# A change to a kernel

A Trainium2 kernel in raw Bass for eight cores. Each change is traced through the code before it is run; then its result is given, and at the end why.

## The inputs

From the reference program:

~~~python
D_MODEL = 2048
BATCH = 4
SEQ = 2048
DEPTH = 1
DEC_BATCH = 128
DEC_SEQ = 4
PAST_LEN = 16384
D_MIX = D_MODEL
D_POOL = D_MIX // 2
D_SSM = D_MIX - D_POOL
POOL_WINDOWS = (2, 4, 8, 16)
N_POOL_GROUPS = len(POOL_WINDOWS)
POOL_GROUP_DIM = D_POOL // N_POOL_GROUPS
POOL_BUF = max(POOL_WINDOWS) - 1
SSM_GROUP_CH = 16
N_SSM_GROUPS = D_SSM // SSM_GROUP_CH
SSM_STATE = 64
N_MEM = 256
N_XHEADS = 4
XHEAD_DIM = D_MODEL // N_XHEADS
D_FF = 5632
CONV_W = 3
CONV_BUF = CONV_W - 1
ALPHA = (2.0 * DEPTH) ** 0.25
BETA = (8.0 * DEPTH) ** -0.25
LN_EPS = 1e-5
~~~

The reference program's inputs, by name, type and shape, before any split over the cores:

~~~text
x_prompt: float32 [4, 2048, 2048]
x_sample: float32 [128, 4, 2048]
mem_prompt: float32 [4, 256, 2048]
state_pool: float32 [1, 128, 15, 1024]
state_ssm_re: float32 [1, 128, 64, 64]
state_ssm_im: float32 [1, 128, 64, 64]
state_conv: float32 [1, 128, 2, 5632]
cache_mem_k: float32 [1, 128, 256, 4, 512]
cache_mem_v: float32 [1, 128, 256, 4, 512]
w_in: float32 [1, 2048, 2048]
w_pool: float32 [1, 4, 256, 256]
pool_scale: float32 [1, 1024]
lambda_re: float32 [1, 64, 64]
lambda_im: float32 [1, 64, 64]
log_step: float32 [1, 64]
b_re: float32 [1, 64, 64, 16]
b_im: float32 [1, 64, 64, 16]
c_re: float32 [1, 64, 16, 64]
c_im: float32 [1, 64, 16, 64]
d_skip: float32 [1, 1024]
w_glu: float32 [1, 1024, 1024]
b_glu: float32 [1, 1024]
w_out: float32 [1, 2048, 2048]
ln1_g: float32 [1, 2048]
ln1_b: float32 [1, 2048]
w_q: float32 [1, 2048, 2048]
w_k: float32 [1, 2048, 2048]
w_v: float32 [1, 2048, 2048]
w_o: float32 [1, 2048, 2048]
ln2_g: float32 [1, 2048]
ln2_b: float32 [1, 2048]
w_gate: float32 [1, 2048, 5632]
w_up: float32 [1, 2048, 5632]
conv_w: float32 [1, 3, 5632]
conv_b: float32 [1, 5632]
w_down: float32 [1, 5632, 2048]
ln3_g: float32 [1, 2048]
ln3_b: float32 [1, 2048]
~~~

## The kernel

This version passes the check below. Parts that the changes do not touch are left out, as marked.

~~~python
import numpy as np
import contextlib
import concourse.bass as bass
import concourse.mybir as mybir
from concourse.bass_utils import run_bass_kernel_spmd
F32 = mybir.dt.float32
BF16 = mybir.dt.bfloat16
AF = mybir.ActivationFunctionType
ALU = mybir.AluOpType
AX = mybir.AxisListType
NCORES = 8
D = 2048
KC = 16
# ... lines 14 to 18 left out
FC = 44
# ... lines 20 to 22 left out
NOWN = 1024
NSMP = 64
NCOL = NOWN + 2 + NSMP
C_SMP = NOWN + 2
ALPHA = 2.0 ** 0.25
EPS = 1e-5
# ... lines 29 to 34 stand in the diff
MR = 81
ZR = MR + 1
NPW = 48
NGRP = 6
F0 = (0, 4, 12, 20, 28, 36, FC)
SCALE = float(HD) ** -0.5
POOL_M = (1, 3, 5)
# ... lines 42 to 44 left out
OFF_AT = 69760
OFF_UUP = 100352
OFF_BT = 104640
# ... lines 48 to 54 left out
OFF_LNT = 196896
OFF_MISC = 198656
OFF_PARAM = 211712
WS_SLOT = 8192
# ... lines 59 to 69 left out
    def up(self, name, key, by=1):
        s = self.sem(name)
        self.count[name] += by
        self.table[name, key] = self.count[name]
        return s, by
    def dma(self, name, key):
        return self.up(name, key, 16)
    def at(self, name, key):
        return self.sem(name), (1 if self.known is None else self.known[name, key])
# ... lines 79 to 86 left out
        self.bank, self.before, self.after, self.level, self.turn = [], [], [], {}, 0
    def new(self, bank=None, drains=1):
        if bank is None:
            bank, self.turn = self.turn % 6, self.turn + 1
        self.bank.append(bank)
        self.before.append(self.level.get(bank, 0))
        self.level[bank] = self.before[-1] + drains
        self.after.append(self.level[bank])
        return len(self.bank) - 1
def build_program(nc, sig, io):
    def din(name, shape):
        io["ins"][name] = nc.dram_tensor(name, list(shape), F32, kind="ExternalInput").ap()
        return io["ins"][name]
    def dout(name, shape):
        return nc.dram_tensor(name, list(shape), F32, kind="ExternalOutput").ap()
    def sb(name, shape, dt, off):
        nbytes = int(np.prod(shape[1:])) * (2 if dt == BF16 else 4)
        assert off % 32 == 0 and off + nbytes <= SB_END, (name, off, nbytes)
        return nc.alloc_sbuf_tensor_at(name, list(shape), dt, offset=SB_BASE + off).ap()
# ... lines 106 to 122 left out
    xr = din("xr", [128, KC, NCOL])
# ... lines 124 to 130 left out
    w_o = din("w_o", [8, 128, KC, 256])
    kTs = din("kTs", [16, 128, KC, NMEM])
    vs = din("vs", [16, 128, 2, D])
    w_gate = din("w_gate", [22, 128, KC, 256])
    w_up = din("w_up", [22, 128, KC, 256])
    w_down = din("w_down", [NGRP, 8, 128, 8, 256])
# ... lines 137 to 147 left out
    yT = dout("yT", [128, KC, NCOL])
# ... lines 149 to 201 left out
    SP = sb("SP", [128, 32, 2, K1], F32, 161792)
# ... lines 203 to 212 left out
    TMP = [sb("TMP%d" % par, [128, 2, 128], F32, o + 1024 * par) for par in range(2)]
# ... lines 214 to 219 stand in the diff
    LNT = [sb("LNT%d" % i, [128, NCOL], F32, OFF_LNT + i * 4384) for i in range(3)]
    ONES = sb("ONES", [128, 128], F32, OFF_PARAM)
    GB = [sb("GB%d" % i, [128, 2, KC], F32, OFF_PARAM + 512 + 128 * i) for i in range(3)]
    GBA = [sb("GBA%d" % i, [128, 2, KC], F32, OFF_LNT + 13152 + 128 * i) for i in range(2)]
    KT = sb("KT", [128, KC, NMEM], BF16, OFF_XT)
    VV = sb("VV", [128, 2, D], BF16, OFF_XT + 8192)
# ... lines 226 to 232 stand in the diff
    o = OFF_XT
    GE = [sb("GE%d" % i, [128, NCOL], F32, o + 4384 * i) for i in range(2)]; o += 8768
    CA = sb("CA", [128, C_SMP], F32, o); o += 4128
# ... lines 236 to 242 left out
    UE = [sb("UE%d" % i, [128, NCOL], BF16, OFF_XT + 20288 + 2208 * (i + 1)) for i in range(2)]
    ACTG = [sb("ACTG%d" % i, [128, 8, NCOL], BF16, OFF_BT + 17440 * i) for i in range(2)]
    tiles = Tiles()
# ... lines 246 to 273 left out
    t_z = {(m, hf): tiles.new(B_BF + hf, drains=1 + 2 * hf) for m in range(8) for hf in range(2)}
    t_glu = [[tiles.new() for _ in BLOCKS] for _ in range(8)]
    t_out, t_kv = [], {}
    for b in range(8):
# ... lines 278 to 286 stand in the diff
    t_q = [[tiles.new() for _ in BLOCKS] for _ in range(16)]
    att = [(128, 128 * t, h, None) for t in range(8) for h in range(NH)]
    att += [(2, 1024, h, None) for h in range(NH)] + [(4, None, h, q) for q in range(16) for h in range(NH)]
    NA = len(att)
    t_s, t_pt, t_o = {}, {}, {}
    for i in range(NA + 2):
        if i < NA:
            t_s[i] = tiles.new(drains=2)
        if 0 <= i - 1 < NA:
# ... lines 296 to 317 stand in the diff
        return PS[b] if b < 6 else PSBF[b - 6]
    def full(t):
        return sig.sem("tile_full"), t + 1
    def fill(t):
        assert sig.up("tile_full", t)[1] == 1 and sig.count["tile_full"] == t + 1, t
        return sig.sem("tile_full"), 1
    def free(t):
        return sig.sem("bank%d_drained" % tiles.bank[t]), before[t]
    def drain(t):
        return sig.up("bank%d_drained" % tiles.bank[t], t)
    def drained(t, n=None):
        v = tiles.after[t] if n is None else before[t] + n
# ... lines 330 to 340 stand in the diff
        w_free[key] = last_in.get(slot)
        last_in[slot] = last_tile
        w_view[key] = buf[:, 0:kcw * ncols].rearrange("p (k n) -> p k n", n=ncols)
# ... lines 344 to 348 left out
    for b in range(8):
        plan_load("main", j, ("out", b), KC, 256, t_out[2 * b + 1][2]); j += 1
        plan_load("main", j, ("k", b), KC, 256, t_kv["k", b]); j += 1
    for k in KV_REST:
# ... lines 353 to 372 stand in the diff
    sc_view = lambda v: v.rearrange("p s c -> p (s c)")
    smp_iq = lambda v: v.rearrange("p (i q) -> p q i", q=16)
    def pe_program(pe):
        for src, half, s8 in U_ORDER:
# ... lines 377 to 396 left out
        for src, i in TR_ORDER:
# ... lines 398 to 512 left out
        for m in range(8):
            for hf in range(2):
                t = t_z[m, hf]
                pe.wait_ge(*free(t))
                for jj in range(8):
                    ins = pe.transpose(out=bank(t)[:, jj * ZR:jj * ZR + MR],
# ... lines 519 to 533 stand in the diff
                            ins.then_inc(*fill(t))
# ... lines 535 to 538 left out
        def memory_block(kind, b):
            W, t = w_view[kind, b], t_kv[kind, b]
# ... lines 541 to 547 left out
            ins.then_inc(*fill(t))
        for b in range(8):
            linear("out", KC, 2 * b + 2, ABT, t_out, first=2 * b)
# ... lines 551 to 581 stand in the diff
        pe.wait_ge(*drained(t_q[15][2]))
        for i in range(NA + 2):
            if i < NA:
# ... lines 585 to 606 left out
            if 0 <= i - 2 < NA:
# ... lines 608 to 614 left out
                for dc in range(4):
                    for mt in range(2):
                        ins = pe.matmul(out=bank(t)[:, dc * 128:dc * 128 + n], lhsT=V[:, mt, (4 * h + dc) * 128:(4 * h + dc + 1) * 128],
# ... lines 618 to 631 stand in the diff
                    for t in grid:
                        pe.wait_ge(*free(t))
                    for kc in range(KC):
                        for t, (c0, c1) in zip(grid, BLOCKS):
                            ins = pe.matmul(out=bank(t)[:, 0:c1 - c0], lhsT=W[:, kc, (f % 2) * 128:(f % 2) * 128 + 128],
                                            rhs=AT[:, kc, c0:c1], start=(kc == 0), stop=(kc == KC - 1))
                            if kc == KC - 1:
                                ins.then_inc(*fill(t))
        def down(gi):
            nf = n_f(gi)
            pe.wait_ge(*sig.at("act_g", F0[gi + 1] - 1))
            for mo in range(16):
                W = w_view["d", gi, mo // 2]
# ... lines 645 to 648 left out
                for fl in range(nf):
                    for t, (c0, c1) in zip(t_dn[gi, mo], BLOCKS):
                        ins = pe.matmul(out=bank(t)[:, 0:c1 - c0], lhsT=W[:, fl, (mo % 2) * 128:(mo % 2) * 128 + 128],
# ... lines 652 to 663 stand in the diff
        return eng.tensor_copy(out=out, in_=src)
    def tr_copies(eng, me):
        eng.wait_ge(*sig.at("table_step", "last_y"))
        for n, (src, i) in enumerate(TR_ORDER):
# ... lines 668 to 677 left out
    def act_program(act):
# ... lines 679 to 686 left out
        for src, half, s8 in U_ORDER:
# ... lines 688 to 757 left out
        for mo in range(8):
            for t, (c0, c1) in zip(t_glu[mo], BLOCKS):
                act.wait_ge(*full(t))
                if n >= 2:
                    act.wait_ge(*sig.at("glu_mul", n - 2))
# ... lines 763 to 797 stand in the diff
            act.wait_ge(*full(t))
            act.activation(out=STG[kind, b], in_=v, func=AF.Copy).then_inc(*drain(t))
# ... lines 800 to 816 stand in the diff
        for i in range(NA + 2):
            if i < NA:
# ... lines 819 to 838 left out
        for f in range(FC):
            ta, tb, tc = t_g[f]
            ge, ue = GE[f % 2], UE[f % 2]
            act.wait_ge(*full(ta))
            if f >= 2:
                act.wait_ge(*sig.at("conv_t", (f - 2, "w0")))
            act.activation(out=ge[:, 0:364], in_=bank(ta)[:, 0:364], func=AF.Copy).then_inc(*drain(ta))
            act.wait_ge(*full(tb))
            act.activation(out=ge[:, 364:728], in_=bank(tb)[:, 0:364], func=AF.Copy).then_inc(*drain(tb))
            act.wait_ge(*full(tc))
            act.activation(out=ge[:, 728:C_SMP], in_=bank(tc)[:, 0:C_SMP - 728], func=AF.Copy).then_inc(*drain(tc))
            act.wait_ge(*full(t_up[f][0]))
            if f >= 2:
                act.wait_ge(*sig.at("act_g", f - 2))
            act.activation(out=ue[:, 0:364], in_=bank(t_up[f][0])[:, 0:364], func=AF.Copy).then_inc(*drain(t_up[f][0]))
            act.wait_ge(*drained(tc, 1))
            act.activation(out=ge[:, 896:C_SMP:65], in_=ge[:, 896:C_SMP:65], func=AF.Copy, scale=FL[:, 0:1]).then_inc(*sig.up("ge_halo", f))
            act.activation(out=PCV[:, f, :], in_=ge[:, 960:C_SMP:65], func=AF.Copy).then_inc(*sig.up("pcv_done", f))
            act.wait_ge(*drained(tc))
            act.activation(out=SCV[:, f, :, :], in_=GS[:, :, 4:6], func=AF.Copy).then_inc(*sig.up("scv_done", f))
# ... lines 859 to 865 left out
            if f >= 1:
                act.wait_ge(*sig.at("act_g", f - 1))
            act.activation(out=SL[:, 0:C_SMP], in_=CA, func=AF.Silu).then_inc(*sig.up("silu", (f, 0)))
# ... lines 869 to 875 stand in the diff
            k = key or step_n[0]
# ... lines 877 to 879 left out
        tt = lambda out, a, b, op: dve.tensor_tensor(out=out, in0=a, in1=b, op=op)
# ... lines 881 to 906 left out
        step(dve.reciprocal(out=sm["den"], in_=sm["den"]))
# ... lines 908 to 1006 left out
        def t_mats(q):
            for par in range(2):
# ... lines 1009 to 1015 left out
                for gi in range(2):
                    g = 2 * (2 * q + gi) + par
                    ins = dve.scalar_tensor_tensor(out=TDO[q % 2][par][:, gi, 0:128], in0=IDB, scalar=DSK[:, g:g + 1],
# ... lines 1019 to 1038 left out
        for mo in range(8):
            for t, (c0, c1) in zip(t_glu[mo], BLOCKS):
                dve.wait_ge(*drained(t))
                if n == 0:
                    dve.wait_ge(*drained(t_z[7, 0]))
                    dve.wait_ge(*drained(t_z[7, 1]))
# ... lines 1045 to 1093 stand in the diff
                t, S_ = t_s[i], SM[i % 4]
                dve.wait_ge(*full(t))
                dve.reduce_max(out=S_[0:n, 0:1], in_=bank(t)[0:n, 0:NMEM], axis=AX.X).then_inc(*drain(t))
# ... lines 1097 to 1102 left out
            if 0 <= i - 1 < NA:
# ... lines 1104 to 1106 left out
                if i - 1 >= 4:
# ... lines 1108 to 1115 stand in the diff
        def conv(gi):
            for f in range(F0[gi], F0[gi + 1]):
                tc = t_g[f][2]
                ge, ue = GE[f % 2], UE[f % 2]
                dve.wait_ge(*full(tc))
                dve.wait_ge(*drained(tc, 1))
                if f >= 1:
                    dve.wait_ge(*sig.at("conv_as", f - 1))
                if f == 0:
                    dve.wait_ge(*sig.at("conv_hist", 0))
                dve.tensor_copy(out=GS[:, :, 0:2], in_=SCV[:, f, :, :])
                dve.tensor_copy(out=GS[:, :, 2:6], in_=smp_iq(bank(tc)[:, 298:362])).then_inc(*drain(tc))
                if f >= 2:
                    dve.wait_ge(*sig.at("act_g", f - 2))
                for t, (c0, c1) in list(zip(t_up[f], BLOCKS))[1:]:
                    dve.wait_ge(*full(t))
                    dve.tensor_copy(out=ue[:, c0:c1], in_=bank(t)[:, 0:c1 - c0]).then_inc(*drain(t))
                w0, w1 = CW[:, f, 0:1], CW[:, f, 1:2]
                dve.wait_ge(*sig.at("conv_a", f))
                dve.wait_ge(*sig.at("ge_halo", f))
                pair = lambda v, a, n: v[:, a:a + 2 * n].rearrange("p (s k) -> p s k", k=n)
                stt(CA[:, 64:896], ge[:, 0:832], w1, CA[:, 64:896])
                stt(CA[:, 0:64], ge[:, 961:1025], w1, CA[:, 0:64])
                ca_end = pair(CA, 896, 65)[:, :, 1:65]
                stt(ca_end, pair(ge, 832, 65)[:, :, 0:64], w1, ca_end).then_inc(*sig.up("conv_t", (f, "w1")))
                dve.wait_ge(*sig.at("conv_t", (f, "w1")))
                stt(CA[:, 128:896], ge[:, 0:768], w0, CA[:, 128:896])
                ca_two = pair(CA, 0, 64)
                stt(ca_two, pair(ge, 896, 65)[:, :, 0:64], w0, ca_two)
                stt(ca_end, pair(ge, 768, 64), w0, ca_end).then_inc(*sig.up("conv_t", (f, "w0")))
                dve.wait_ge(*sig.at("conv_as", f))
                dve.wait_ge(*drained(tc))
                stt(AS, GS[:, :, 1:5], w1, AS).then_inc(*sig.up("conv_t", (f, "s1")))
                dve.wait_ge(*sig.at("conv_t", (f, "s1")))
                stt(AS, GS[:, :, 0:4], w0, AS).then_inc(*sig.up("conv_t", (f, "s0")))
                dve.wait_ge(*sig.at("silu", (f, 1)))
                dve.wait_ge(*drained(t_up[f][0]))
                dve.wait_ge(*drained(t_up[f][2]))
# ... lines 1154 to 1159 stand in the diff
                    dve.wait_ge(*full(t))
# ... lines 1161 to 1180 stand in the diff
        for st in range(m // 2 + 1):
# ... lines 1182 to 1201 left out
        tt = lambda out, a, b, op: eng.tensor_tensor(out=out, in0=a, in1=b, op=op)
        own = SBF[:, ri, gs, 1:65].rearrange("p g (b k) -> p g b k", k=16)
        loc = SP[:, gs, ri, 64:128].rearrange("p g (b k) -> p g b k", k=16)
        last, x1, x2 = SP[:, gs, ri, 62], C[0][:, :, 0, 0], C[1][:, :, 0, 0]
# ... lines 1206 to 1219 left out
        eng.tensor_copy(out=own[:, :, :, 0], in_=HB[:, 4:8, ri, gs].rearrange("p b g -> p g b"))
        tt(own[:, :, :, 1:16], C[0], loc[:, :, :, 0:15], ALU.add).then_inc(*sig.up(name, gr))
    def pool_program(pool):
        def load(key, src):
            if w_free[key] is not None:
                pool.wait_ge(*full(w_free[key]))
            pool.dma_start(out=w_view[key], in_=src, max_dma_last_dim=8192).then_inc(*sig.dma(w_slot[key], key))
        tt = lambda out, a, b, op: pool.tensor_tensor(out=out, in0=a, in1=b, op=op)
# ... lines 1228 to 1296 left out
        def hstep(ins, key=None):
# ... lines 1298 to 1330 left out
        for k in range(4):
            load(*order[k])
            if k == 0:
                pool.dma_start(out=MT, in_=memT, max_dma_last_dim=8192).then_inc(*sig.dma("mem", 0))
        for i in range(2):
# ... lines 1336 to 1355 stand in the diff
            load(("q", b), w_q[b])
# ... lines 1357 to 1390 stand in the diff
        sp.dma_start(out=MV, in_=mvals).then_inc(*sig.dma("mv", 0))
        for n in ("bre", "bim", "cre", "cim"):
            sp.dma_start(out=sm[n], in_=ssm_in[n]).then_inc(*sig.dma("ld_" + n, 0))
        sp.dma_start(out=ONES, in_=ones_d).then_inc(*sig.dma("ones", 0))
        sp.dma_start(out=DSK, in_=dskT).then_inc(*sig.dma("dsk", 0))
        sp.dma_start(out=PSC, in_=pscale).then_inc(*sig.dma("psc", 0))
        sp.dma_start(out=BG, in_=b_glu).then_inc(*sig.dma("bglu", 0))
# ... lines 1398 to 1403 left out
        sp.dma_start(out=INVC, in_=invc).then_inc(*sig.dma("invc", 0))
        sp.wait_ge(*full(t_tr["o", 7]))
        sp.dma_start(out=PH, in_=poolT).then_inc(*sig.dma("hist", 0))
        sp.wait_ge(*sig.at("es_rolled", 7))
        sp.dma_start(out=s_pool, in_=PH).then_inc(*sig.dma("spool", 0))
        sp.wait_ge(*sig.at("pps", 7))
        sp.dma_start(out=p_pool, in_=PPS).then_inc(*sig.dma("ppool", 0))
        sp.wait_ge(*sig.at("pt_done", 7))
        sp.dma_start(out=H0, in_=h0_d).then_inc(*sig.dma("h0", 0))
        sp.wait_ge(*sig.at("hb", (1, 8)))
        sp.dma_start(out=p_ssm, in_=HB[:, 8, :, :]).then_inc(*sig.dma("p_ssm", 0))
        sp.wait_ge(*sig.at("h0_step", "out"))
        sp.dma_start(out=s_ssm, in_=H0).then_inc(*sig.dma("s_ssm", 0))
# ... lines 1417 to 1419 left out
        for kind, b in [("k", b) for b in range(8)] + KV_REST:
# ... lines 1421 to 1425 left out
        sp.dma_start(out=CW, in_=convw).then_inc(*sig.dma("cw", 0))
        sp.dma_start(out=FL, in_=flag).then_inc(*sig.dma("fl", 0))
        sp.dma_start(out=SCV, in_=convT).then_inc(*sig.dma("conv_hist", 0))
        sp.wait_ge(*sig.at("pcv_done", FC - 1))
# ... lines 1430 to 1438 stand in the diff
        @block.tensor
        def _(e):
            pe_program(e)
        @block.scalar
        def _(e):
# ... lines 1444 to 1478 left out
    sp = inp["state_pool"][0, 16 * c:16 * c + 16]
# ... lines 1480 to 1534 left out
    xr = _cols(own, xs, halo)
# ... lines 1536 to 1560 left out
    sh["w_gate"] = _tile_w(inp["w_gate"][0], 256)
    sh["w_up"] = _tile_w(inp["w_up"][0], 256)
    wd = inp["w_down"][0].reshape(FC, 128, 8, 256)
    wdp = np.zeros((NGRP, 8, 128, 8, 256), np.float32)
    for gi in range(NGRP):
# ... lines 1566 to 1581 left out
        sig = Signals(nc, stack, known)
# ... lines 1583 to 1586 left out
        _, _, counts = build_once(None)
        nc, ins, _ = build_once(counts)
# ... lines 1589 to 1592 left out
    nc, ins = build()
# ... lines 1594 to 1619 left out
        yT = o["yT"].transpose(1, 0, 2).reshape(D, NCOL)
# ... lines 1621 to 1638 left out
~~~

## The check

Each version is built for the chip and then run in the instruction-level simulator with its race detector on. The run must end, and the outputs must be finite and agree with the reference within bounds. A version can fail by a data race, a semaphore race, a deadlock, NaN or inf, wrong values, a read of memory that it has not written, or a refusal by the build. The simulator fills memory that was never written with NaN and refuses most reads of bytes that still belong to an earlier tile. The race detector takes semaphore waits and drains, with what follows from them, as order. Queue order serves between TensorE's matmuls and transposes, except in the row-tile case below; on another engine it does not order a compute instruction's write after an earlier compute instruction's read, whatever the distance. It also counts as data races, when nothing orders them, two engines on one PSUM bank and 32-partition quadrant, reads included; two matmuls from different row tiles of one tiling mode into one bank and quadrant; and two Pool instructions in which different Q7 cores both read or both write the same 16 partitions, the cores being counted from each operand's start partition. A wait on an engine's compute instruction covers its earlier compute instructions. Most reads of SBUF or PSUM bytes last written under another tensor's name are refused, padding included.

## Change 1, to the kernel above

~~~diff
--- before.py
+++ after.py
@@ -29,6 +29,7 @@
 BLOCKS = ((0, 364), (364, 728), (728, NCOL))
 SB_BASE = 16640
 SB_END = 212736
+PARTS = (((0, 3),), ((0, 2), (2, 3)), ((0, 2), (2, 3)))
 TWO_PI_LO = 6.283185
 MAGIC = 12582912.0
 K1 = 144
@@ -214,6 +215,8 @@
     Z2 = sb("Z2", [MR, 8, 16, 8, CH], BF16, 161792)
     ZT = sb("ZT", [128, 8, NCOL], BF16, OFF_AT)
     WS = [sb("ws%d" % i, [128, WS_SLOT // 2], BF16, OFF_WS + i * WS_SLOT) for i in range(4)]
+    WBT = [sb("wbt%d" % i, [128, WS_SLOT // 2], BF16, OFF_BT + i * WS_SLOT) for i in range(4)]
+    WAT = [sb("wat%d" % i, [128, WS_SLOT // 2], BF16, OFF_AT + i * WS_SLOT) for i in range(4)]
     RT = sb("RT", [128, KC, NCOL], F32, OFF_RT)
     AT = sb("AT", [128, KC, NCOL], BF16, OFF_AT)
     BT = sb("BTt", [128, KC, NCOL], BF16, OFF_BT)
@@ -226,7 +229,7 @@
     MT = sb("MT", [128, KC, NMEM], BF16, OFF_MT)
     STG = {}
     for i in range(16):
-        STG["kv"[i // 8], i % 8] = sb("STG%d" % i, [128, 2, 256], F32, OFF_AT + 2048 * i if i < 8 else OFF_BT + 2048 * (i - 8))
+        STG["kv"[i // 8], i % 8] = sb("STG%d" % i, [128, 2, 256], F32, OFF_AT + 2048 * i if i < 8 else OFF_BT + 18496 + 2048 * (i - 8))
     QT, OT = BT, AT
     PB = [sb("PB%d" % i, [128, 2, 256], BF16, OFF_LNT + 1024 * i) for i in range(4)]
     SM = [sb("SM%d" % i, [128, 8], F32, OFF_LNT + 4096 + 32 * i) for i in range(4)]
@@ -278,9 +281,13 @@
         t_out += [[tiles.new() for _ in BLOCKS] for _ in range(2)]
         t_kv["k", b] = tiles.new(drains=2)
     t_ln = {}
-    def plan_ln(i):
-        t_ln[i] = ([tiles.new(drains=2) for _ in BLOCKS], [tiles.new() for _ in BLOCKS])
-    plan_ln(0)
+    def cols(i, p):
+        b0, b1 = PARTS[i][p]
+        return BLOCKS[b0][0], BLOCKS[b1 - 1][1]
+    def plan_ln(i, p):
+        b0, b1 = PARTS[i][p]
+        t_ln[i, p] = ([tiles.new(drains=2) for _ in range(b0, b1)], [tiles.new() for _ in range(b0, b1)])
+    plan_ln(0, 0)
     KV_REST = [("v", b) for b in range(8)]
     for k in KV_REST:
         t_kv[k] = tiles.new(drains=2)
@@ -296,22 +303,38 @@
             t_pt[i - 1] = tiles.new(B_BF + (i - 1) % 2)
         if 0 <= i - 2 < NA:
             t_o[i - 2] = tiles.new()
-    t_wo = [[tiles.new() for _ in BLOCKS] for _ in range(16)]
-    plan_ln(1)
+    def plan_parts(i, grid):
+        for p, (b0, b1) in enumerate(PARTS[i]):
+            for mo in range(16):
+                for b in range(b0, b1):
+                    grid[mo][b] = tiles.new()
+                if p == 1 and mo == 1:
+                    plan_ln(i, 0)
+        plan_ln(i, 1)
+    t_wo = [[None] * 3 for _ in range(16)]
+    plan_parts(1, t_wo)
     t_g, t_up, t_dn = {}, {}, {}
     def n_f(gi):
         return F0[gi + 1] - F0[gi]
-    def plan_gu(gi):
-        for f in range(F0[gi], F0[gi + 1]):
+    def plan_gu(fs):
+        for f in fs:
             t_g[f] = (tiles.new(), tiles.new(), tiles.new(drains=2))
             t_up[f] = [tiles.new() for _ in BLOCKS]
-    plan_gu(0)
-    for gi in range(NGRP):
-        if gi + 1 < NGRP:
-            plan_gu(gi + 1)
+    t_g[0], t_up[0], t_g[1] = [None] * 3, [None] * 3, [None] * 3
+    FIRST = ((t_g[0], "g", 0), (t_up[0], "u", 0), (t_g[1], "g", 1))
+    for b0, b1 in PARTS[1]:
+        for grid, kind, f in FIRST:
+            for b in range(b0, b1):
+                grid[b] = tiles.new(drains=2 if kind == "g" and b == 2 else 1)
+    t_up[1] = [tiles.new() for _ in BLOCKS]
+    plan_gu(range(2, F0[1]))
+    for gi in range(NGRP - 2):
+        plan_gu(range(F0[gi + 1], F0[gi + 2]))
         for mo in range(16):
             t_dn[gi, mo] = [tiles.new() for _ in BLOCKS]
-    plan_ln(2)
+    plan_gu(range(F0[NGRP - 1], FC))
+    t_last = [[None] * 3 for _ in range(16)]
+    plan_parts(2, t_last)
     before = tiles.before
     def bank(t):
         b = tiles.bank[t]
@@ -330,11 +353,15 @@
         return sig.sem("bank%d_drained" % tiles.bank[t]), v
     w_slot, w_free, w_view, last_in = {}, {}, {}, {}
     def plan_load(ring, i, key, kcw, ncols, last_tile):
-        slot = {"main": i % 4, "gu": i % 3, "dn": "3" + "ab"[i % 2], "ip": "p%d" % (i % 2)}[ring]
+        slot = {"main": i % 4, "gu": i % 3, "dn": "3" + "ab"[i % 2], "ip": "p%d" % (i % 2), "bt": "bt%d" % i, "last": "l%d" % i}[ring]
         if ring == "dn":
             buf = WS[3][:, 2048 * (i % 2):2048 * (i % 2) + 2048]
         elif ring == "ip":
             buf = WIP[i % 2].rearrange("p k n -> p (k n)")
+        elif ring == "bt":
+            buf = WBT[i - 4]
+        elif ring == "last":
+            buf = (WS[i // 2] if i < 8 else WAT[i // 2 - 4])[:, 2048 * (i % 2):2048 * (i % 2) + 2048]
         else:
             buf = WS[slot]
         w_slot[key] = "ws%s_loaded" % slot
@@ -353,20 +380,30 @@
         plan_load("main", j, k, KC, 256, t_kv[k]); j += 1
     for b in range(8):
         plan_load("main", j, ("q", b), KC, 256, t_q[2 * b + 1][2]); j += 1
+    for b in range(4, 8):
+        last_in["bt%d" % b] = t_s[NA - 1]
     for q in range(16):
         i_last = 36 + 4 * q + 3
         plan_load("main", j, ("sk", q), KC, NMEM, t_s[i_last]); j += 1
         plan_load("main", j, ("sv", q), 2, D, t_o[i_last]); j += 1
     for b in range(8):
-        plan_load("main", j, ("wo", b), KC, 256, t_wo[2 * b + 1][2]); j += 1
+        if b < 4:
+            plan_load("main", j, ("wo", b), KC, 256, t_wo[2 * b + 1][2]); j += 1
+        else:
+            plan_load("bt", b, ("wo", b), KC, 256, t_wo[2 * b + 1][2])
     last_in["3a"] = last_in["3b"] = last_in[3]
     for b in range(22):
         plan_load("gu", 2 * b, ("g", b), KC, 256, t_g[2 * b + 1][2])
         plan_load("gu", 2 * b + 1, ("u", b), KC, 256, t_up[2 * b + 1][2])
     j = 0
-    for gi in range(NGRP):
+    for gi in range(NGRP - 2):
         for nb in range(8):
             plan_load("dn", j, ("d", gi, nb), n_f(gi), 256, t_dn[gi, 2 * nb + 1][2]); j += 1
+    for nb in range(8):
+        for k in range(2):
+            n = (6, 4, 0, 2, 8, 10, 12, 14)[nb] + k
+            last_in["l%d" % n] = last_in["3" + "ab"[k]] if n >= 6 and n < 8 else last_in[n // 2] if n < 6 else t_up[FC - 1][2]
+            plan_load("last", n, ("d", NGRP - 2 + k, nb), 8, 256, t_last[2 * nb + 1][2])
     def w_ready(key):
         return sig.at(w_slot[key], key)
     bc = lambda v, n: v.unsqueeze(2).to_broadcast([128, 32, n])
@@ -519,15 +556,15 @@
                                        in_=Z2[:, m, 8 * hf + jj, :, :].rearrange("p g c -> p (g c)"),
                                        identity=IDB[0:MR, 0:MR])
                 ins.then_inc(*fill(t))
-        def linear(kind, kcw, nout, src, grid, per=2, first=0):
+        def linear(kind, kcw, nout, src, grid, per=2, first=0, blocks=(0, 3)):
             for mo in range(first, nout):
                 W = w_view[kind, mo // per]
                 if mo % per == 0:
                     pe.wait_ge(*w_ready((kind, mo // per)))
-                for t in grid[mo]:
+                for t in grid[mo][blocks[0]:blocks[1]]:
                     pe.wait_ge(*free(t))
                 for kc in range(kcw):
-                    for t, (c0, c1) in zip(grid[mo], BLOCKS):
+                    for t, (c0, c1) in list(zip(grid[mo], BLOCKS))[blocks[0]:blocks[1]]:
                         ins = pe.matmul(out=bank(t)[:, 0:c1 - c0], lhsT=W[:, kc, (mo % per) * 128:(mo % per) * 128 + 128],
                                         rhs=src[:, kc, c0:c1], start=(kc == 0), stop=(kc == kcw - 1))
                         if kc == kcw - 1:
@@ -551,31 +588,32 @@
             if b == 0:
                 pe.wait_ge(*sig.at("mem", 0))
             memory_block("k", b)
-        def ln_sums(i):
+        def ln_sums(i, p):
             if i == 0:
                 pe.wait_ge(*sig.at("ones", 0))
             for k, name in ((0, "ln_s1"), (1, "ln_s2")):
-                pe.wait_ge(*sig.at(name, (i, 15)))
-                for t, (c0, c1) in zip(t_ln[i][k], BLOCKS):
+                pe.wait_ge(*sig.at(name, (i, p, 15)))
+                for t, (c0, c1) in zip(t_ln[i, p][k], BLOCKS[slice(*PARTS[i][p])]):
                     pe.wait_ge(*free(t))
                     pe.matmul(out=bank(t)[:, 0:c1 - c0], lhsT=ONES, rhs=LNT[k][:, c0:c1], start=True, stop=True).then_inc(*fill(t))
-        def first_two(pairs, i):
+        def first_few(pairs, i, p):
+            blocks = slice(*PARTS[i][p])
             for _, grid in pairs:
-                for t in grid:
+                for t in grid[blocks]:
                     pe.wait_ge(*free(t))
             for kc in range(KC):
-                pe.wait_ge(*sig.at("ln_out", (i, kc)))
+                pe.wait_ge(*sig.at("ln_out", (i, p, kc)))
                 for lw, grid in pairs:
-                    for t, (c0, c1) in zip(grid, BLOCKS):
+                    for t, (c0, c1) in zip(grid[blocks], BLOCKS[blocks]):
                         ins = pe.matmul(out=bank(t)[:, 0:c1 - c0], lhsT=lw[:, kc, :], rhs=AT[:, kc, c0:c1],
                                         start=(kc == 0), stop=(kc == KC - 1))
                         if kc == KC - 1:
                             ins.then_inc(*fill(t))
-        ln_sums(0)
+        ln_sums(0, 0)
         for kind, b in KV_REST:
             memory_block(kind, b)
         pe.wait_ge(*w_ready(("q", 0)))
-        first_two([(w_view["q", 0][:, :, 128 * k:128 * k + 128], t_q[k]) for k in range(2)], 0)
+        first_few([(w_view["q", 0][:, :, 128 * k:128 * k + 128], t_q[k]) for k in range(2)], 0, 0)
         linear("q", KC, 16, AT, t_q, first=2)
         pe.wait_ge(*drained(t_q[15][0]))
         pe.wait_ge(*drained(t_q[15][1]))
@@ -618,14 +656,19 @@
                                         rhs=PB[(i - 2) % 4][:, 1, mt * 128:mt * 128 + n], start=(mt == 0), stop=(mt == 1))
                 ins.then_inc(*fill(t))
         pe.wait_ge(*drained(t_o[NA - 1]))
-        linear("wo", KC, 16, OT, t_wo)
-        ln_sums(1)
+        linear("wo", KC, 16, OT, t_wo, blocks=PARTS[1][0])
+        linear("wo", KC, 2, OT, t_wo, blocks=PARTS[1][1])
+        ln_sums(1, 0)
+        linear("wo", KC, 16, OT, t_wo, first=2, blocks=PARTS[1][1])
+        ln_sums(1, 1)
         pe.wait_ge(*w_ready(("g", 0)))
         pe.wait_ge(*w_ready(("u", 0)))
-        first_two([(w_view["g", 0][:, :, 0:128], t_g[0]), (w_view["u", 0][:, :, 0:128], t_up[0])], 1)
+        first_chunks = [(w_view[kind, 0][:, :, 128 * f:128 * f + 128], grid) for grid, kind, f in FIRST]
+        first_few(first_chunks, 1, 0)
+        first_few(first_chunks, 1, 1)
         def gate_up(gi):
             for f in range(max(F0[gi], 1), F0[gi + 1]):
-                for kind, grid in (("g", t_g[f]), ("u", t_up[f])):
+                for kind, grid in (("g", t_g[f]), ("u", t_up[f]))[1 if f == 1 else 0:]:
                     W = w_view[kind, f // 2]
                     if f % 2 == 0:
                         pe.wait_ge(*w_ready((kind, f // 2)))
@@ -652,12 +695,37 @@
                                         rhs=ACTG[gi % 2][:, fl, c0:c1], start=(fl == 0), stop=(fl == nf - 1))
                         if fl == nf - 1:
                             ins.then_inc(*fill(t))
+        def down_last(mos, p):
+            blocks = slice(*PARTS[2][p])
+            for mo in mos:
+                for t in t_last[mo][blocks]:
+                    pe.wait_ge(*free(t))
+            for k in range(2):
+                gi = NGRP - 2 + k
+                pe.wait_ge(*sig.at("act_g", F0[gi + 1] - 1))
+                for mo in mos:
+                    W = w_view["d", gi, mo // 2]
+                    pe.wait_ge(*w_ready(("d", gi, mo // 2)))
+                    for fl in range(8):
+                        for t, (c0, c1) in zip(t_last[mo][blocks], BLOCKS[blocks]):
+                            ins = pe.matmul(out=bank(t)[:, 0:c1 - c0], lhsT=W[:, fl, (mo % 2) * 128:(mo % 2) * 128 + 128],
+                                            rhs=ACTG[gi % 2][:, fl, c0:c1], start=(k == 0 and fl == 0), stop=(k == 1 and fl == 7))
+                            if k == 1 and fl == 7:
+                                ins.then_inc(*fill(t))
         gate_up(0)
-        for gi in range(NGRP):
-            if gi + 1 < NGRP:
-                gate_up(gi + 1)
+        for gi in range(NGRP - 2):
+            gate_up(gi + 1)
             down(gi)
-        ln_sums(2)
+        gate_up(NGRP - 1)
+        down_last((0, 1, 2), 0)
+        for mo in range(3, 16):
+            down_last((mo,), 0)
+        for mo in range(2):
+            down_last((mo,), 1)
+        ln_sums(2, 0)
+        for mo in range(2, 16):
+            down_last((mo,), 1)
+        ln_sums(2, 1)
     def evacuate(eng, is_act, out, src):
         if is_act:
             return eng.activation(out=out, in_=src, func=AF.Copy)
@@ -763,35 +831,45 @@
                 act.activation(out=SG[n % 2][:, 0:c1 - c0], in_=bank(t)[:, 0:c1 - c0], func=AF.Sigmoid,
                                bias=BG[:, mo:mo + 1]).then_inc(*drain(t))
                 n += 1
-        def square(i, grid, mo):
-            act.wait_ge(*drained(grid[mo][2]))
+        def square(i, p, grid, mo):
+            c0, c1 = cols(i, p)
+            act.wait_ge(*drained(grid[mo][PARTS[i][p][1] - 1]))
             if mo >= 1:
-                act.wait_ge(*sig.at("ln_s2", (i, mo - 1)))
-            act.activation(out=LNT[2], in_=RT[:, mo, :], func=AF.Square).then_inc(*sig.up("ln_sq", (i, mo)))
-        def means(i):
-            s1 = t_ln[i][0]
-            for b, (c0, c1) in enumerate(BLOCKS):
+                act.wait_ge(*sig.at("ln_s2", (i, p, mo - 1)))
+            act.activation(out=LNT[2][:, c0:c1], in_=RT[:, mo, c0:c1], func=AF.Square).then_inc(*sig.up("ln_sq", (i, p, mo)))
+        def means(i, p):
+            s1 = t_ln[i, p][0]
+            blocks = BLOCKS[slice(*PARTS[i][p])]
+            for b, (c0, c1) in enumerate(blocks):
                 p1 = bank(s1[b])[:, 0:c1 - c0]
                 act.wait_ge(*full(s1[b]))
                 act.activation(out=LNT[0][:, c0:c1], in_=p1, func=AF.Copy, scale=1.0 / D).then_inc(*drain(s1[b]))
                 if b == 0:
-                    act.wait_ge(*sig.at("ln_s2", (i, 15)))
+                    act.wait_ge(*sig.at("ln_s2", (i, p, 15)))
                 act.activation(out=LNT[2][:, c0:c1], in_=p1, func=AF.Square, scale=1.0 / D).then_inc(*drain(s1[b]))
-            for b, (c0, c1) in enumerate(BLOCKS):
-                act.wait_ge(*sig.at("ln_var", (i, b)))
-                act.activation(out=LNT[2][:, c0:c1], in_=LNT[1][:, c0:c1], func=AF.Sqrt).then_inc(*sig.up("ln_std", (i, b)))
+            for b, (c0, c1) in enumerate(blocks):
+                act.wait_ge(*sig.at("ln_var", (i, p, b)))
+                act.activation(out=LNT[2][:, c0:c1], in_=LNT[1][:, c0:c1], func=AF.Sqrt).then_inc(*sig.up("ln_std", (i, p, b)))
             act.wait_ge(*sig.at("gb%d" % i, 1))
-        def gains(i, kc):
-            act.wait_ge(*sig.at("ln_norm_v", (i, kc)))
-            out = AT[:, kc, :] if i < 2 else RT[:, kc, :]
-            act.activation(out=out, in_=RT[:, kc, :], func=AF.Identity, scale=GB[i][:, 0, kc:kc + 1],
-                           bias=GB[i][:, 1, kc:kc + 1]).then_inc(*sig.up("ln_out", (i, kc)))
+        def gains(i, p, kc):
+            c0, c1 = cols(i, p)
+            act.wait_ge(*sig.at("ln_norm", (i, p, kc)))
+            out = AT[:, kc, c0:c1] if i < 2 else RT[:, kc, c0:c1]
+            act.activation(out=out, in_=RT[:, kc, c0:c1], func=AF.Identity, scale=GB[i][:, 0, kc:kc + 1],
+                           bias=GB[i][:, 1, kc:kc + 1]).then_inc(*sig.up("ln_out", (i, p, kc)))
         def layer_norm(i, grid):
             for mo in range(16):
-                square(i, grid, mo)
-            means(i)
+                square(i, 0, grid, mo)
+            square(i, 1, grid, 0)
+            square(i, 1, grid, 1)
+            means(i, 0)
             for kc in range(KC):
-                gains(i, kc)
+                gains(i, 0, kc)
+                if kc + 2 < 16:
+                    square(i, 1, grid, kc + 2)
+            means(i, 1)
+            for kc in range(KC):
+                gains(i, 1, kc)
         def memory_out(kind, b):
             t = t_kv[kind, b]
             v = bank(t).rearrange("p (t c) -> p t c", t=2)
@@ -800,17 +878,18 @@
             out = KT[:, 2 * b:2 * b + 2, :] if kind == "k" else VV[:, :, 256 * b:256 * b + 256]
             act.activation(out=out, in_=v, func=AF.Copy).then_inc(*drain(t))
         for mo in range(16):
-            square(0, t_out, mo)
+            square(0, 0, t_out, mo)
             if mo % 2:
                 memory_out("k", mo // 2)
-        means(0)
+        means(0, 0)
         act.wait_ge(*sig.at("st_first", 7))
         for kc in range(KC):
-            gains(0, kc)
+            gains(0, 0, kc)
             if kc < len(KV_REST):
                 memory_out(*KV_REST[kc])
-        act.wait_ge(*sig.at("st_rest", ("v", 7)))
         for mo in range(16):
+            if mo == 8:
+                act.wait_ge(*sig.at("st_rest", ("v", 7)))
             for t, (c0, c1) in zip(t_q[mo], BLOCKS):
                 act.wait_ge(*full(t))
                 act.activation(out=QT[:, mo, c0:c1], in_=bank(t)[:, 0:c1 - c0], func=AF.Copy, scale=SCALE).then_inc(*drain(t))
@@ -869,7 +948,7 @@
             act.wait_ge(*sig.at("conv_t", (f, "s0")))
             act.activation(out=SL[:, C_SMP:NCOL].rearrange("p (i q) -> p q i", q=16), in_=AS,
                            func=AF.Silu).then_inc(*sig.up("silu", (f, 1)))
-        layer_norm(2, [t_dn[NGRP - 1, mo] for mo in range(16)])
+        layer_norm(2, t_last)
     def dve_program(dve):
         step_n = [0]
         def step(ins, key=None):
@@ -1045,49 +1124,85 @@
                 ins = tt(ABT[:, 8 + mo, c0:c1], SG[n % 2][:, 0:c1 - c0], ZT[:, mo, c0:c1], ALU.mult)
                 ins.then_inc(*sig.up("glu_mul", n))
                 n += 1
-        def residual(i, grid):
-            for mo in range(16):
-                if i == 0 and mo % 4 == 0:
-                    dve.wait_ge(*sig.at("xr%d" % (mo // 4), 0))
-                for b, (t, (c0, c1)) in enumerate(zip(grid[mo], BLOCKS)):
-                    dve.wait_ge(*full(t))
-                    x = RT[:, mo, c0:c1]
-                    if i == 0:
-                        dve.scalar_tensor_tensor(out=x, in0=x, scalar=ALPHA, in1=bank(t)[:, 0:c1 - c0], op0=ALU.mult,
-                                                 op1=ALU.add).then_inc(*drain(t))
-                    else:
-                        dve.wait_ge(*(sig.at("ln_scaled", (0, mo)) if i == 1 else drained(t_dn[NGRP - 2, mo][2])))
-                        tt(x, x, bank(t)[:, 0:c1 - c0], ALU.add).then_inc(*drain(t))
-                square_sum(i, mo)
-        def square_sum(i, mo):
-            dve.wait_ge(*sig.at("ln_sq", (i, mo)))
+        def residual(i, p, grid, mo):
+            if i == 0 and mo % 4 == 0:
+                dve.wait_ge(*sig.at("xr%d" % (mo // 4), 0))
+            if mo == 15:
+                square_sum(i, p, 14)
+            for b in range(*PARTS[i][p]):
+                t, (c0, c1) = grid[mo][b], BLOCKS[b]
+                dve.wait_ge(*full(t))
+                x = RT[:, mo, c0:c1]
+                if i == 0:
+                    dve.scalar_tensor_tensor(out=x, in0=x, scalar=ALPHA, in1=bank(t)[:, 0:c1 - c0], op0=ALU.mult,
+                                             op1=ALU.add).then_inc(*drain(t))
+                else:
+                    dve.wait_ge(*(sig.at("ln_scaled", (0, mo)) if i == 1 else drained(t_dn[NGRP - 3, mo][2])))
+                    tt(x, x, bank(t)[:, 0:c1 - c0], ALU.add).then_inc(*drain(t))
+            if mo == 15:
+                square_sum(i, p, 15)
+            elif mo:
+                square_sum(i, p, mo - 1)
+        def square_sum(i, p, mo):
+            c0, c1 = cols(i, p)
+            s, x = LNT[1][:, c0:c1], LNT[2][:, c0:c1]
+            dve.wait_ge(*sig.at("ln_sq", (i, p, mo)))
             if mo:
-                dve.wait_ge(*sig.at("ln_s2", (i, mo - 1)))
-                tt(LNT[1], LNT[1], LNT[2], ALU.add).then_inc(*sig.up("ln_s2", (i, mo)))
+                dve.wait_ge(*sig.at("ln_s2", (i, p, mo - 1)))
+                tt(s, s, x, ALU.add).then_inc(*sig.up("ln_s2", (i, p, mo)))
             else:
-                dve.tensor_copy(out=LNT[1], in_=LNT[2]).then_inc(*sig.up("ln_s2", (i, mo)))
-        def layer_norm(i):
-            s1, s2 = t_ln[i]
-            for b, (c0, c1) in enumerate(BLOCKS):
+                dve.tensor_copy(out=s, in_=x).then_inc(*sig.up("ln_s2", (i, p, mo)))
+        def deviations(i, p):
+            s1, s2 = t_ln[i, p]
+            blocks = BLOCKS[slice(*PARTS[i][p])]
+            for b, (c0, c1) in enumerate(blocks):
                 var = LNT[1][:, c0:c1]
                 dve.wait_ge(*full(s2[b]))
                 dve.wait_ge(*drained(s1[b]))
                 dve.scalar_tensor_tensor(out=var, in0=bank(s2[b])[:, 0:c1 - c0], scalar=1.0 / D, in1=LNT[2][:, c0:c1],
                                          op0=ALU.mult, op1=ALU.subtract).then_inc(*drain(s2[b]))
                 dve.wait_ge(*drained(s2[b]))
-                dve.tensor_scalar(out=var, in0=var, scalar1=EPS, scalar2=None, op0=ALU.add).then_inc(*sig.up("ln_var", (i, b)))
-            for b, (c0, c1) in enumerate(BLOCKS):
-                dve.wait_ge(*sig.at("ln_std", (i, b)))
-                dve.reciprocal(out=LNT[1][:, c0:c1], in_=LNT[2][:, c0:c1]).then_inc(*sig.up("ln_rstd", (i, b)))
-            normalize(dve, "v", i, list(range(KC)))
-            if i < 2:
-                dve.wait_ge(*sig.at("gba", 0))
-                for kc in range(KC):
-                    dve.wait_ge(*sig.at("ln_out", (i, kc)))
-                    dve.tensor_scalar(out=RT[:, kc, :], in0=RT[:, kc, :], scalar1=GBA[i][:, 0, kc:kc + 1], scalar2=GBA[i][:, 1, kc:kc + 1],
-                                      op0=ALU.mult, op1=ALU.add).then_inc(*sig.up("ln_scaled", (i, kc)))
-        residual(0, t_out)
-        layer_norm(0)
+                dve.tensor_scalar(out=var, in0=var, scalar1=EPS, scalar2=None, op0=ALU.add).then_inc(*sig.up("ln_var", (i, p, b)))
+            for b, (c0, c1) in enumerate(blocks):
+                dve.wait_ge(*sig.at("ln_std", (i, p, b)))
+                dve.reciprocal(out=LNT[1][:, c0:c1], in_=LNT[2][:, c0:c1]).then_inc(*sig.up("ln_rstd", (i, p, b)))
+            for b in range(len(blocks)):
+                dve.wait_ge(*sig.at("ln_rstd", (i, p, b)))
+        def normalize(i, p, kcs):
+            c0, c1 = cols(i, p)
+            for kc in kcs:
+                x = RT[:, kc, c0:c1]
+                tt(x, x, LNT[0][:, c0:c1], ALU.subtract).then_inc(*sig.up("ln_mid", (i, p, kc)))
+            for kc in kcs:
+                x = RT[:, kc, c0:c1]
+                dve.wait_ge(*sig.at("ln_mid", (i, p, kc)))
+                tt(x, x, LNT[1][:, c0:c1], ALU.mult).then_inc(*sig.up("ln_norm", (i, p, kc)))
+        def rescale(i, kcs):
+            dve.wait_ge(*sig.at("gba", 0))
+            for kc in kcs:
+                dve.wait_ge(*sig.at("ln_out", (i, len(PARTS[i]) - 1, kc)))
+                dve.tensor_scalar(out=RT[:, kc, :], in0=RT[:, kc, :], scalar1=GBA[i][:, 0, kc:kc + 1], scalar2=GBA[i][:, 1, kc:kc + 1],
+                                  op0=ALU.mult, op1=ALU.add).then_inc(*sig.up("ln_scaled", (i, kc)))
+        def layer_norm(i, grid):
+            for mo in range(16):
+                residual(i, 0, grid, mo)
+            residual(i, 1, grid, 0)
+            residual(i, 1, grid, 1)
+            deviations(i, 0)
+            for k in range(0, KC, 2):
+                normalize(i, 0, (k, k + 1))
+                if k + 2 < 16:
+                    residual(i, 1, grid, k + 2)
+                    residual(i, 1, grid, k + 3)
+            deviations(i, 1)
+            for k in range(0, KC, 2):
+                normalize(i, 1, (k, k + 1))
+        for mo in range(16):
+            residual(0, 0, t_out, mo)
+        deviations(0, 0)
+        for k in range(0, KC, 2):
+            normalize(0, 0, (k, k + 1))
+        rescale(0, range(KC))
         for i in range(NA + 1):
             if i < NA:
                 n = att[i][0]
@@ -1108,8 +1223,7 @@
                     dve.wait_ge(*full(t_o[i - 5]))
                 dve.tensor_copy(out=PB[(i - 1) % 4][:, 1, :].rearrange("p (t k) -> p t k", t=2)[:, :, 0:n],
                                 in_=bank(t)[:, 0:256].rearrange("p (t k) -> p t k", t=2)[:, :, 0:n]).then_inc(*drain(t))
-        residual(1, t_wo)
-        layer_norm(1)
+        layer_norm(1, t_wo)
         def stt(out, in0, sc, in1):
             return dve.scalar_tensor_tensor(out=out, in0=in0, scalar=sc, in1=in1, op0=ALU.mult, op1=ALU.add)
         dve.wait_ge(*sig.at("cw", 0))
@@ -1154,6 +1268,8 @@
                 if gi >= 2 and f == F0[gi]:
                     dve.wait_ge(*full(t_dn[gi - 2, 15][2]))
                 tt(ACTG[gi % 2][:, f - F0[gi], :], SL, ue, ALU.mult).then_inc(*sig.up("act_g", f))
+                if gi == 0:
+                    rescale(1, range(4 * f, 4 * f + 4))
         def down(gi):
             for mo in range(16):
                 for t, (c0, c1) in zip(t_dn[gi, mo], BLOCKS):
@@ -1161,20 +1277,11 @@
                     dve.wait_ge(*(drained(t_dn[gi - 1, mo][2]) if gi else sig.at("ln_scaled", (1, mo))))
                     tt(RT[:, mo, c0:c1], RT[:, mo, c0:c1], bank(t)[:, 0:c1 - c0], ALU.add).then_inc(*drain(t))
         conv(0)
-        for gi in range(NGRP - 1):
+        for gi in range(NGRP - 2):
             conv(gi + 1)
             down(gi)
-        residual(2, [t_dn[NGRP - 1, mo] for mo in range(16)])
-        layer_norm(2)
-    def normalize(eng, me, i, kcs):
-        for b in range(3):
-            eng.wait_ge(*sig.at("ln_rstd", (i, b)))
-        for k in range(0, len(kcs), 2):
-            for kc in kcs[k:k + 2]:
-                eng.tensor_tensor(out=RT[:, kc, :], in0=RT[:, kc, :], in1=LNT[0], op=ALU.subtract).then_inc(*sig.up("ln_mid_" + me, (i, kc)))
-            for kc in kcs[k:k + 2]:
-                eng.wait_ge(*sig.at("ln_mid_" + me, (i, kc)))
-                eng.tensor_tensor(out=RT[:, kc, :], in0=RT[:, kc, :], in1=LNT[1], op=ALU.mult).then_inc(*sig.up("ln_norm_" + me, (i, kc)))
+        conv(NGRP - 1)
+        layer_norm(2, t_last)
     def pool_sums(eng, me, m):
         cur, curs, ci = E[m % 2], Es[m % 2], m % 2
         base = 4 if me == "pool" else 2
@@ -1336,20 +1443,22 @@
             pool.wait_ge(*sig.at("gb%d" % i, 1))
             ins = pool.tensor_scalar(out=GBA[i], in0=GB[i], scalar1=ALPHA, scalar2=None, op0=ALU.mult)
         ins.then_inc(*sig.up("gba", 0))
-        def chunk_sum(i, grid, mo):
-            pool.wait_ge(*drained(grid[mo][2]))
+        def chunk_sum(i, p, grid, mo):
+            c0, c1 = cols(i, p)
+            s = LNT[0][:, c0:c1]
+            pool.wait_ge(*drained(grid[mo][PARTS[i][p][1] - 1]))
             if mo == 1:
-                tt(LNT[0], RT[:, 0, :], RT[:, 1, :], ALU.add).then_inc(*sig.up("ln_s1", (i, mo)))
+                tt(s, RT[:, 0, c0:c1], RT[:, 1, c0:c1], ALU.add).then_inc(*sig.up("ln_s1", (i, p, mo)))
             elif mo > 1:
-                pool.wait_ge(*sig.at("ln_s1", (i, mo - 1)))
-                tt(LNT[0], LNT[0], RT[:, mo, :], ALU.add).then_inc(*sig.up("ln_s1", (i, mo)))
+                pool.wait_ge(*sig.at("ln_s1", (i, p, mo - 1)))
+                tt(s, s, RT[:, mo, c0:c1], ALU.add).then_inc(*sig.up("ln_s1", (i, p, mo)))
         n = 4
         for mo in range(16):
             if mo % 2:
                 for _ in range(2):
                     load(*order[n])
                     n += 1
-            chunk_sum(0, t_out, mo)
+            chunk_sum(0, 0, t_out, mo)
         for k in range(n, len(order)):
             load(*order[k])
         for b in range(8):
@@ -1357,34 +1466,34 @@
         for q in range(16):
             load(("sk", q), kTs[q])
             load(("sv", q), vs[q])
-        for b in range(4):
+        for b in range(8):
             load(("wo", b), w_o[b])
         for mo in range(16):
-            if mo % 2 == 1:
-                b = mo // 2 + 4
-                if b < 8:
-                    load(("wo", b), w_o[b])
-            chunk_sum(1, t_wo, mo)
-        load(("g", 0), w_gate[0])
-        load(("u", 0), w_up[0])
+            chunk_sum(1, 0, t_wo, mo)
+        for mo in range(16):
+            chunk_sum(1, 1, t_wo, mo)
+            if mo == 2:
+                load(("g", 0), w_gate[0])
+            if mo == 4:
+                load(("u", 0), w_up[0])
         def gate_up(gi):
             for b in range(F0[gi] // 2, F0[gi + 1] // 2):
                 if b:
                     load(("u", b), w_up[b])
                 if b + 1 < 22:
                     load(("g", b + 1), w_gate[b + 1])
-        last = [t_dn[NGRP - 1, mo] for mo in range(16)]
         gate_up(0)
-        for gi in range(NGRP):
-            if gi + 1 < NGRP:
-                gate_up(gi + 1)
+        for gi in range(NGRP - 2):
+            gate_up(gi + 1)
             for nb in range(8):
                 load(("d", gi, nb), w_down[gi, nb][:, 0:n_f(gi), :])
-                if gi == NGRP - 1 and nb >= 2:
-                    for mo in (2 * nb - 4, 2 * nb - 3):
-                        chunk_sum(2, last, mo)
-        for mo in range(12, 16):
-            chunk_sum(2, last, mo)
+        gate_up(NGRP - 1)
+        for nb in range(8):
+            for gi in (NGRP - 2, NGRP - 1):
+                load(("d", gi, nb), w_down[gi, nb])
+        for p in range(2):
+            for mo in range(16):
+                chunk_sum(2, p, t_last, mo)
     def sp_program(sp):
         for n in ("lstep", "lre", "lim"):
             sp.dma_start(out=sm[n], in_=ssm_in[n]).then_inc(*sig.dma("ld_" + n, 0))
@@ -1430,9 +1539,11 @@
         sp.dma_start(out=p_conv, in_=PCV).then_inc(*sig.dma("pcv", 0))
         sp.wait_ge(*sig.at("scv_done", FC - 1))
         sp.dma_start(out=s_conv, in_=SCV).then_inc(*sig.dma("scv", 0))
-        for q in range(8):
-            sp.wait_ge(*sig.at("ln_out", (2, 2 * q + 1)))
-            sp.dma_start(out=yT[:, 2 * q:2 * q + 2, :], in_=RT[:, 2 * q:2 * q + 2, :]).then_inc(*sig.dma("yT%d" % (q % 4), q // 4))
+        for p in range(2):
+            c0, c1 = cols(2, p)
+            for q in range(8):
+                sp.wait_ge(*sig.at("ln_out", (2, p, 2 * q + 1)))
+                sp.dma_start(out=yT[:, 2 * q:2 * q + 2, c0:c1], in_=RT[:, 2 * q:2 * q + 2, c0:c1]).then_inc(*sig.dma("yT%d" % (q % 4), (p, q)))
         for n in ("spool", "ppool", "p_ssm", "s_ssm", "st_first", "st_rest", "pcv", "scv", "yT0", "yT1", "yT2", "yT3"):
             sp.wait_ge(*sig.total(n))
     with nc.Block() as block:
~~~

### Trace

1. Hunks in order.
 - `PARTS` splits norms 1 and 2 into blocks 0–1 and block 2.
 - `WBT` (4 × 8192 B at OFF_BT) and `WAT` (4 × 8192 B at OFF_AT) are new. STG for "v" moves to OFF_BT+18496.
 - The tile plan changes: `plan_ln(i, p)`, `plan_parts`, `FIRST`, `t_last`.
 - Load rings "bt" and "last" are added.
 - PE gets `blocks=`, `ln_sums(i, p)`, `first_few` and `down_last`.
 - ACT gets part-wise square, means and gains, and its `st_rest` wait moves to mo 8.
 - DVE gets part-wise residuals, deviations and normalize, and `rescale(1, ...)` moves into conv(0).
 - Pool reorders loads and sums. SP stores yT per part.

2. SBUF extents. AT is 16·1090·2 = 34880 B, from 69760 to 104640; BT is 104640 to 139520. WAT ends at 102528 and WBT at 137408. STG "v" covers 123136 to 139520, exactly BT's end. All new offsets are multiples of 32.

3. Does QT overwrite STG "v" before it is stored? QT rows 0–7 end at 8·2180 = 17440, below 18496. Row 8 crosses it, and `if mo == 8: act.wait_ge(*sig.at("st_rest", ("v", 7)))` stands there. Closed.

4. Ring "bt". Key "bt4" to "bt7" gets `last_in["bt%d" % b] = t_s[NA - 1]`, and QT's readers are the score matmuls. NA = 32+4+64 = 100, and tile t_s[99] is the last of them. The DMA therefore lands after QT is dead. ACTG later overwrites WBT only behind gate tiles, which PE fills after all wo work.

5. Ring "last". n = 6,7 are the halves of WS[3], freed by "3a" and "3b"; n = 4,5 use WS[2], freed by `last_in[2]` (u block 20); n = 0,1 use WS[0], freed by t_g[43][2]; n = 2,3 use WS[1], freed by t_up[43][2]. WAT waits for t_up[43][2], the last reader of AT. Each half is 8·256 = 2048 elements, so it fits.

6. Plan order against PE order for wo. The plan is part 0 mo 0–15, part 1 mo 0–1, ln(1,0), part 1 mo 2–15, ln(1,1). PE makes the same calls, so `fill`'s assertion on `t + 1` holds. Similarly `down_last((0, 1, 2), 0)` opens 6 tiles in 6 banks and fills them in plan order.

7. Do the interleaved norm loops block each other? At k = 0 DVE does normalize 0,1, then residual(1,2), whose `square_sum` is for 1, then residual(1,3), which waits `ln_sq` of 2. ACT reaches square 2 after gains(0), which needs only normalize 0. Mid trip k = 6: residual 9 waits square 8, behind gains(6), already normalized. Last k = 12: residual 15 waits squares 14 and 15, behind gains 12 and 13, both normalized. No cycle here.

8. AT under LN 1 part 0. Gains write AT columns 0–727 while PE still reads OT columns 728–1089. PE's part 0 reads precede ln_sums(1,0), and `act.wait_ge(*full(s1[b]))` orders ACT after it. Disjoint and ordered.

9. Now the first gate chunks. Plan: `for b0, b1 in PARTS[1]: for grid, kind, f in FIRST: for b in range(b0, b1)`. Part 0 creates g0b0, g0b1, u0b0, u0b1, g1b0, g1b1. Part 1 creates g0b2, u0b2, g1b2. `new` takes `self.turn % 6` for each, so with g0b0 on bank x (mod 6) the nine tiles sit on x, x+1, x+2, x+3, x+4, x+5, x, x+1, x+2. Thus g0b2 follows g0b0, u0b2 follows g0b1, and g1b2 follows u0b0 = t_up[0][0].

10. Can part 1 get its banks? `first_few(first_chunks, 1, 1)` begins `for _, grid in pairs: for t in grid[blocks]: pe.wait_ge(*free(t))`. All three free waits precede any matmul of the part. free(g0b2) needs the drain of g0b0, and free(u0b2) needs that of g0b1; ACT at f = 0 gives both after `full(ta)` and `full(tb)`. free(g1b2) needs the drain of t_up[0][0].

11. Who drains t_up[0][0]? DVE's conv takes `list(zip(t_up[f], BLOCKS))[1:]`, so not block 0. Only ACT does, with `act.activation(out=ue[:, 0:364], ...).then_inc(*drain(t_up[f][0]))`. On ACT's queue that line stands after `act.wait_ge(*full(tc))` and the copy of tc, where tc = t_g[0][2] = g0b2.

12. When is g0b2 full? `full(t)` asks tile_full ≥ t+1. After part 0 the count is g1b1's index + 1, one short for g0b2. PE increments next at kc = 15 of part 1, behind the free(g1b2) wait. So PE waits for ACT's drain of t_up[0][0], and ACT waits for PE's fill of g0b2. Could DVE break it? In conv f = 0 DVE itself first waits `full(tc)` and `drained(tc, 1)`. Pool and SP issue no bank drain in these lines. The Trainium skill says ScalarE's queue is strict FIFO, so ACT's later copy cannot overtake its wait.

13. Could part 0 already fail? Its six frees cover wo part 1 mo 12–15 and the two ln(1,1) tiles, all drained by DVE residuals, ACT means and DVE deviations, none behind gate tiles. PE reaches part 1, so the cycle is met.

14. Remaining places. `rescale(1, ...)` waits `ln_out` of the last part, and down(0) waits `ln_scaled`. Residual 2 waits t_dn[3, mo]. The yT stores cover separate columns and only their totals are awaited. None of these adds an earlier fault.

15. Forecast: the run should stop for ever at the second `first_few` of norm 1, with PE on the bank of t_up[0][0] and ACT on t_g[0][2]. It depends on no timing, and no race or wrong value was found ahead of it.

Verdict before the run: it deadlocks (chance of passing: 3 in 100).

### Result

The version deadlocked.

~~~text
DeadlockException: Deadlock detected!
simulate(): machine quiescent with 5 timeline(s) still parked — deadlock:
  Core 0: ACT waits for PE, PE waits for ACT.
  Core 0: ACT is stuck at I-16497 (EventSemaphore, just before kernel.py:928): tile_full (Sem102) is 746 and must be >= 747. PE I-8105 (Matmult, kernel.py:608) would add 1, but comes 62 instructions after I-8043, where PE is stuck; 503 more instructions would add to it.
  Core 0: PE is stuck at I-8043 (EventSemaphore, just before kernel.py:608): bank2_drained (Sem109) is 144 and must be >= 145. ACT I-16500 (Activation, kernel.py:932) would add 1, but comes 3 instructions after I-16497, where ACT is stuck; 127 more instructions would add to it.
  Core 0: PL is stuck at I-23259 (EventSemaphore, just before kernel.py:1333): tile_full (Sem102) is 746 and must be >= 749. PE I-8105 (Matmult, kernel.py:608) would add 1, but comes 62 instructions after I-8043, where PE is stuck; 503 more instructions would add to it.
  Core 0: DVE is stuck at I-20488 (EventSemaphore, just before kernel.py:1240): tile_full (Sem102) is 746 and must be >= 747. PE I-8105 (Matmult, kernel.py:608) would add 1, but comes 62 instructions after I-8043, where PE is stuck; 503 more instructions would add to it.
  Core 0: SP is stuck at I-23606 (EventSemaphore, just before kernel.py:1539): pcv_done (Sem191) is 0 and must be >= 44. ACT I-16503 (Activation, kernel.py:935) would add 1, but comes 6 instructions after I-16497, where ACT is stuck; 43 more instructions would add to it.
~~~

## Trying a fix

Steps 10 to 12 found this fault. PE is stuck on bank2_drained at 144 of 145, the free bank of `t_g[1][2]`, owed by ACT's copy of `t_up[0][0]`; ACT is stuck on tile_full at 746 of 747, the fill of `t_g[0][2]`. ACT must drain `t_up[0][0]` before waiting for `tc`.

~~~diff
--- before.py
+++ after.py
@@ -925,10 +925,10 @@
             act.wait_ge(*full(tb))
             act.activation(out=ge[:, 364:728], in_=bank(tb)[:, 0:364], func=AF.Copy).then_inc(*drain(tb))
-            act.wait_ge(*full(tc))
-            act.activation(out=ge[:, 728:C_SMP], in_=bank(tc)[:, 0:C_SMP - 728], func=AF.Copy).then_inc(*drain(tc))
             act.wait_ge(*full(t_up[f][0]))
             if f >= 2:
                 act.wait_ge(*sig.at("act_g", f - 2))
             act.activation(out=ue[:, 0:364], in_=bank(t_up[f][0])[:, 0:364], func=AF.Copy).then_inc(*drain(t_up[f][0]))
+            act.wait_ge(*full(tc))
+            act.activation(out=ge[:, 728:C_SMP], in_=bank(tc)[:, 0:C_SMP - 728], func=AF.Copy).then_inc(*drain(tc))
             act.wait_ge(*drained(tc, 1))
             act.activation(out=ge[:, 896:C_SMP:65], in_=ge[:, 896:C_SMP:65], func=AF.Copy, scale=FL[:, 0:1]).then_inc(*sig.up("ge_halo", f))
~~~

At f = 0 all three bank drains that part 1 needs now follow part 0 fills alone, so PE can fill `t_g[0][2]`. For later f the up tiles sit on banks other than that f's gate block 2, so waiting for them first closes no new cycle. Drain counts per bank are unchanged. The remaining risk is a fault after this point, in the feed-forward groups, norm 2 or left-out lines, that the deadlock hid. Chance of passing: 87 in 100.

The patched version passed the check.

The run confirms that the order is sound here; the patched version was not run on a chip. The patch cures the cycle but over-orders: for f ≥ 1 the copy of `tc` now also waits for `t_up[f][0]`, which nothing there requires. "ACT must drain" is too strong: the order was needed at f = 0 alone, and PE could instead fill `t_g[0][2]` before asking for the bank of `t_g[1][2]`.

## Why change 1 failed

Before the change `first_two` opened only the six tiles of `t_g[0]` and `t_up[0]`, on six banks. `t_g[0][2]` was therefore filled without waiting for any drain of `t_up[0]`.

The rule comes from the code and the Trainium skill: a wait holds what follows it, and ScalarE's queue is strict FIFO. A chip would hang as well; the kernel was not run there.

The trace in hindsight. Steps 9 to 12 decided it, and they hold. The recount agrees with the message: I-8043 to I-8105 is 62 instructions, that is fifteen groups of one wait and three matmuls, then the wait and first matmul of kc = 15. I-8043 is therefore the last of the `free` waits.

The result also settles step 13, since PE got through part 0, and step 10's claim that the banks of g0b0 and g0b1 are drained. No second fault showed in the run of the patched version.

To carry over. When an accumulation pass is split into parts whose tiles reuse PSUM banks, list for each part's up-front bank waits who drains the earlier tile, and check that no wait ahead of that drain on the drainer's queue needs, directly or through another engine, a tile that is filled only after those bank waits.
